# A change to a kernel

A Trainium2 kernel in Tile. Each change is traced through the code before it is run; then its result is given, and at the end why.

## The inputs

From the reference program:

~~~python
D_MODEL = 1024
BATCH = 1
SEQ = 1024
DEPTH = 1
N_MIXERS = 2
N_HGRN_LAYERS = (DEPTH + N_MIXERS - 1) // N_MIXERS
N_ATTN_LAYERS = (DEPTH - 1 + N_MIXERS - 1) // N_MIXERS
HGRN_HEAD_DIM = 128
HGRN_HEADS = D_MODEL // HGRN_HEAD_DIM
HGRN_CHUNK = 64
ATTN_HEADS = 16
ATTN_HEAD_DIM = D_MODEL // ATTN_HEADS
DILATED_GROUPS = ((128, 1), (512, 4), (2048, 16))
N_GROUPS = len(DILATED_GROUPS)
ATTN_BLOCK = 128
MLP_HIDDEN = 4 * D_MODEL
NORM_EPS = 1e-6
MIX_WIDTH = D_MODEL
CONV_WIDTH = MIX_WIDTH // 2
CONV_GROUPS = 8
CONV_K = 3
RET_WIDTH = MIX_WIDTH - CONV_WIDTH
RET_HEADS = 4
RET_HEAD_DIM = RET_WIDTH // RET_HEADS
RET_CHUNK = 128
ROPE_BASE = 10000.0
D_FF = 4 * D_MODEL
IN_COLS = 3 * CONV_WIDTH + 4 * RET_WIDTH
_drawn_inputs = setup_inputs
def setup_inputs(seed=0):
    out = dict(first_inputs(seed))
    for name, value in second_inputs(seed + 1).items():
        if name != "x":
            out[name + "_2"] = value
    return out
def setup_inputs(seed=0):
    import zlib
    import numpy as np
    out = dict(_drawn_inputs(seed))
    spreads = {}
    factors = {'hgrn_out_norm': 3.254, 'ret_norm_g_2': 3.215, 'norm_mlp': 2.721, 'conv_norm_g_2': 2.883}
    for name, (base, spread) in spreads.items():
        noise = np.random.default_rng([zlib.crc32(name.encode()), seed]).standard_normal(out[name].shape)
        drawn = base * np.exp(spread * noise) if base else spread * noise
        out[name] = __import__('jax').numpy.asarray(drawn.astype(out[name].dtype))
    for name, factor in factors.items():
        out[name] = (out[name] * factor).astype(out[name].dtype)
    return out
~~~

## The kernel

This version passes the check below. Parts that the changes do not touch are left out, as marked.

~~~python
from collections import defaultdict, deque
from contextlib import ExitStack
import numpy as np
import concourse.bacc as bacc
import concourse.bass as bass
import concourse.tile as tile
from concourse import mybir
from concourse.bass_utils import run_bass_kernel_spmd
F32 = mybir.dt.float32
F32R = mybir.dt.float32r
I32 = mybir.dt.int32
U8 = mybir.dt.uint8
AF = mybir.ActivationFunctionType
ALU = mybir.AluOpType
MUL, ADD, SUB, MAX = ALU.mult, ALU.add, ALU.subtract, ALU.max
AX = mybir.AxisListType
P = 128
T = 1024
D = 1024
KT = 8
HALF = 512
NCH = 8
EPS = 1e-6
HEAD_SCALE = float(np.float32(128.0) ** np.float32(-0.5))
N_SLOTS = 51
N_TMP = 6
N_LOOK = 2
N_SLABS = 204
LEVELS = (1, 2, 4, 8, 16, 32, 64)
C_IDENT, C_ONES = 0, 128
C_NMIX, C_NMLP, C_NFIN, C_LB, C_ONORM, C_N1, C_N2, C_FIN = (256 + 8 * i for i in range(8))
C_CW, C_CG, C_RG, C_ZETA, C_BLK = 320, 332, 336, 340, 344
C_N = 346
class Slots:
    def __init__(self, pool, n):
        self.pool = pool
        self.ready = deque(range(n))
        self.where = {}
        self.count = 0
    def get(self, name, dt=F32, shape=(P, T)):
        i = self.ready.popleft()
        self.count += 1
        t = self.pool.tile(list(shape), dt, tag=f"s{i}", name=f"{name}_{self.count}")
        self.where[id(t)] = (i, t)
        return t
    def put(self, *tiles):
        for t in tiles:
            self.ready.append(self.where.pop(id(t))[0])
class Kernel:
    def __init__(self, tc, ctx, x, w, consts, masks, tab, out):
        self.tc, self.nc = tc, tc.nc
        self.x_dram, self.w_dram, self.c_dram = x, w, consts
        self.m_dram, self.tab_dram, self.out_dram = masks, tab, out
        cp = ctx.enter_context(tc.tile_pool(name="consts", bufs=1))
        self.cp = cp
        self.sm = ctx.enter_context(tc.tile_pool(name="small", bufs=2))
        self.tp = ctx.enter_context(tc.tile_pool(name="tmp", bufs=N_TMP))
        self.slots = Slots(ctx.enter_context(tc.tile_pool(name="slots", bufs=1)), N_SLOTS)
        self.acc = ctx.enter_context(tc.tile_pool(name="acc", bufs=4, space=bass.MemoryType.PSUM))
        self.ps2 = ctx.enter_context(tc.tile_pool(name="ps2", bufs=4, space=bass.MemoryType.PSUM))
        self.slot = 0
        self.plan = defaultdict(list)
        self.n = 0
        self.stage = {}
        self.split = {}
        self.next_load = 0
        self.next_split = 0
        self.next_use = 0
        self.look = N_LOOK
    def nm(self, s):
        self.n += 1
        return f"{s}{self.n}"
    def tmp(self, shape=(P, HALF), dt=F32):
        return self.tp.tile(list(shape), dt, tag="tmp", name=self.nm("tmp"))
    def bank(self, shape=(P, HALF)):
        return self.ps2.tile(list(shape), F32, tag="ps2", name=self.nm("ps"))
    def accb(self):
        return self.acc.tile([P, HALF], F32, tag="acc", name=self.nm("acc"))
    def col(self, i, n=1):
        return self.cs[:, i:i + n]
    def at(self, delay, fn):
        self.plan[self.slot + delay].append(fn)
    def tick(self):
        for fn in self.plan.pop(self.slot, ()):
            fn()
        self.slot += 1
    def drain(self):
        while self.plan:
            self.tick()
    def load_next(self):
        i = self.next_load
        self.next_load += 1
        t = self.slots.get("w")
        self.nc.sync.dma_start(t, self.w_dram[i])
        self.stage[i] = t
    def split_next(self):
        i = self.next_split
        self.next_split += 1
        st = self.stage.pop(i)
        hi, lo = self.split_of(st)
        self.slots.put(st)
        self.split[i] = (hi, lo)
    def split_of(self, src):
        hi = self.slots.get("hi", F32R)
        lo = self.slots.get("lo", F32R)
        self.nc.scalar.copy(hi, src)
        self.nc.vector.tensor_tensor(lo, src, hi.bitcast(F32), op=SUB)
        return hi, lo
    def use(self, n=1):
        i = self.next_use
        self.next_use += n
        while self.next_split < min(i + n, N_SLABS):
            self.split_next()
        for _ in range(self.next_split, min(i + max(n, self.look + 1), N_SLABS)):
            self.at(1, self.split_next)
        while self.next_load < min(i + max(n, self.look + 1) + 2, N_SLABS):
            self.load_next()
        return [self.split.pop(j) for j in range(i, i + n)]
    def done(self, ws):
        for hi, lo in ws:
            self.slots.put(hi, lo)
    def mm3(self, ps, ah, al, bh, bl, start, stop):
        mm = self.nc.tensor.matmul
        mm(ps, lhsT=ah, rhs=bh, start=start, stop=False)
        mm(ps, lhsT=ah, rhs=bl, start=False, stop=False)
        mm(ps, lhsT=al, rhs=bh, start=False, stop=stop)
    def unit(self, w, src, half):
        hi, lo = w
        ps = self.accb()
        tk = slice(half * HALF, (half + 1) * HALF)
        for k in range(KT):
            xh, xl = src[k]
            c = slice(k * P, (k + 1) * P)
            self.mm3(ps, hi[:, c], lo[:, c], xh[:, tk], xl[:, tk], k == 0, k == KT - 1)
            if k == 3:
                self.tick()
        self.tick()
        return ps
    def unit_b(self, ws, src, pair, ps=None):
        if ps is None:
            ps = self.accb()
        for j in range(2):
            self.col_b(ws, src, 2 * pair + j, 0, KT, ps[:, j * 256:(j + 1) * 256])
            self.tick()
        return ps
    def col_b(self, ws, src, t, first, last, ps):
        for k in range(first, last):
            hi, lo = ws[k // 4]
            xh, xl = src[k]
            c = slice((k % 4) * 256, (k % 4 + 1) * 256)
            tk = slice(t * P, (t + 1) * P)
            self.mm3(ps, xh[:, tk], xl[:, tk], hi[:, c], lo[:, c], k == 0, k == KT - 1)
    def rsqrt(self, ss, n, scale, square=False, engine=None):
        ve = engine or self.nc.vector
        ms = self.sm.tile([P, n], F32, tag=f"ms{n}", name=self.nm("ms"))
        z = self.sm.tile([P, n], F32, tag=f"z{n}", name=self.nm("z"), bufs=4)
        t = self.sm.tile([P, n], F32, tag=f"t{n}", name=self.nm("t"))
        dv = self.nc.vector
        dv.tensor_scalar(ms, ss, scale, EPS, op0=MUL, op1=ADD)
        dv.tensor_scalar(z.bitcast(I32), ms.bitcast(I32), -0.5, 1597463007.0, op0=MUL, op1=ADD)
        for _ in range(3):
# ... lines 162 to 171 left out
        return z
    def square_in(self, xt, j, half, sqs, gain=1.0, engine=None):
        tk = slice(half * HALF, (half + 1) * HALF)
        if j == 0:
            self.nc.scalar.activation(sqs[:, tk], xt[:, tk], AF.Square, scale=gain)
        else:
            s = self.tmp()
            self.nc.scalar.activation(s, xt[:, tk], AF.Square, scale=gain)
            (engine or self.nc.vector).tensor_tensor(sqs[:, tk], sqs[:, tk], s, op=ADD)
    def split_x(self, xt, gain, u, half):
        tk = slice(half * HALF, (half + 1) * HALF)
        uh, ul = u
        self.nc.scalar.activation(uh[:, tk], xt[:, tk], AF.Copy, scale=gain)
        self.nc.vector.scalar_tensor_tensor(ul[:, tk], xt[:, tk], gain, uh[:, tk].bitcast(F32), op0=MUL, op1=SUB)
    def stats(self, sqs, half):
        ps = self.bank()
        for c in range(4):
            t0 = half * HALF + c * P
            self.nc.tensor.matmul(ps[:, c:c + 1], lhsT=sqs[:, t0:t0 + P], rhs=self.col(C_ONES), start=True, stop=True)
        return ps
    def spread(self, z, n):
        b = self.tmp()
        bv = b.rearrange("p (c k) -> p c k", k=P)[:, :n]
        self.nc.vector.tensor_copy(bv, z[:, :, None].to_broadcast([P, n, P]))
        return b
    def turn(self, b):
        ps = self.bank()
        for c in range(4):
            self.nc.tensor.matmul(ps[:, c * P:(c + 1) * P], lhsT=b[:, c * P:(c + 1) * P],
                                  rhs=self.ident, start=True, stop=True)
        return ps
    def norm_rows(self, sqs, half, rb, square=False, delay=2, then=None):
        ps = self.stats(sqs, half)
        z = self.rsqrt(ps[:, :4], 4, 1.0 / D, square)
        b = self.spread(z, 4)
        def fin():
            pr = self.turn(b)
            self.nc.scalar.copy(rb[:, half * HALF:(half + 1) * HALF], pr)
            if then is not None:
                then()
        self.at(delay, fin)
        return z
    def hgrn_scan(self, h, qf, kr, f, v):
        nc, S = self.nc, self.slots
        st = {}
        a = self.a_bufs[h % 2]
        a3 = a.rearrange("p (c t) -> p c t", t=P)
        def diag():
            for g in range(2):
                ps = self.bank()
                for c in range(4):
                    t = slice((4 * g + c) * P, (4 * g + c + 1) * P)
                    nc.tensor.matmul(ps[:, c * P:(c + 1) * P], lhsT=kr[:, t], rhs=qf[:, t], start=True, stop=True)
                nc.vector.copy_predicated(a[:, g * HALF:(g + 1) * HALF], self.masks[:, 7 * 512:8 * 512], ps)
            nc.vector.tensor_tensor(qf, qf, f, op=MUL)
            st["tot"] = f
            st["tots"] = S.get("tots")
            st["off"] = 0
# ... lines 230 to 254 left out
        def krt():
            st["krt"] = t = S.get("krt")
            self.transpose7(kr, t, None)
            S.put(kr)
        def states():
            st["s"] = s = S.get("s")
            self.states7(st["krt"], v, s, lambda c: st["tot"][:, c:c + 1])
            S.put(st["krt"], st["tots"])
        def outs():
            st["o"] = self.outputs(a3, v, qf, st["s"])
            S.put(v, qf, st["s"])
            st["os"] = self.head_norm(st["o"])
        def final():
            on = self.on[h] = S.get("on")
            self.turn_heads(st["os"], on, self.col(C_ONORM + h))
            S.put(st["os"])
# ... lines 271 to 276 left out
        self.at(14, final)
    def transpose7(self, src, dst, scale):
        for g in range(2):
            n = 4 - g
            ps = self.bank()
            for c in range(n):
                t = slice((4 * g + c) * P, (4 * g + c + 1) * P)
                self.nc.tensor.transpose(ps[:, c * P:(c + 1) * P], src[:, t], self.ident)
            o = dst[:, g * HALF:g * HALF + n * P]
            if scale is None:
                self.nc.scalar.copy(o, ps[:, :n * P])
            else:
                self.nc.scalar.activation(o, ps[:, :n * P], AF.Copy, scale=scale)
# ... lines 290 to 319 left out
    def head_norm(self, banks):
        nc = self.nc
        ss = self.sm.tile([P, 8], F32, tag="ss8", name=self.nm("ss"))
        for g, ps in enumerate(banks):
# ... lines 324 to 328 left out
        for g, ps in enumerate(banks):
# ... lines 330 to 333 left out
        return os_
    def turn_heads(self, os_, on, gain):
        for g in range(2):
            ps = self.bank()
            for c in range(4):
                t = slice((4 * g + c) * P, (4 * g + c + 1) * P)
                self.nc.tensor.transpose(ps[:, c * P:(c + 1) * P], os_[:, t], self.ident)
            self.nc.scalar.activation(on[:, g * HALF:(g + 1) * HALF], ps, AF.Copy, scale=gain)
    def times_rb(self, ps, half):
        z = self.tmp()
        self.nc.vector.tensor_tensor(z, ps, self.rb[:, half * HALF:(half + 1) * HALF], op=MUL)
        return z
    def gate(self, ps, half, on, yh, yl):
        nc = self.nc
        tk = slice(half * HALF, (half + 1) * HALF)
        z = self.times_rb(ps, half)
        sg = self.tmp()
        nc.scalar.activation(sg, z, AF.Sigmoid)
        nc.vector.tensor_tensor(z, z, sg, op=MUL)
        nc.vector.tensor_tensor(z, z, on[:, tk], op=MUL)
        nc.scalar.copy(yh[:, tk], z)
        nc.vector.tensor_tensor(yl[:, tk], z, yh[:, tk].bitcast(F32), op=SUB)
    def values(self, ps, pair, vs, zs):
        for j in range(2):
            self.values1(ps[:, j * 256:(j + 1) * 256], 2 * pair + j, vs, zs[pair // 2])
    def values1(self, ps, c, vs, z):
        for i in range(2):
            self.nc.scalar.activation(vs[i][:, c * P:(c + 1) * P], ps[:, i * P:(i + 1) * P],
                                      AF.Copy, scale=z[:, c % 4:c % 4 + 1])
    def run(self):
        nc, S = self.nc, self.slots
        self.cs = self.cp.tile([P, C_N], F32, name="cs")
# ... lines 366 to 368 left out
        self.next_load = 2
        def load_x(k, half):
            tk = slice(half * HALF, (half + 1) * HALF)
            nc.sync.dma_start(x[k][:, tk], self.x_dram[k, :, tk])
        def load_w(i):
            c = slice((i % 2) * HALF, (i % 2 + 1) * HALF)
            nc.sync.dma_start(wst[i // 2][:, c], self.w_dram[i // 2][:, c])
# ... lines 376 to 398 left out
        e = sm.tile([P, 8], F32, name="lb_e")
        d = sm.tile([P, 8], F32, name="lb_d")
        self.lb = sm.tile([P, 8], F32, name="lb")
        self.omlb = sm.tile([P, 8], F32, name="omlb")
        self.c1 = sm.tile([P, 8], F32, name="c1")
# ... lines 404 to 412 left out
        sqs = S.get("sqs")
        self.rb = S.get("rb")
# ... lines 415 to 417 left out
        ws = [(S.get("hi", F32R), S.get("lo", F32R)) for _ in range(2)]
# ... lines 419 to 429 left out
        self.next_split = self.next_use = 2
# ... lines 431 to 452 left out
        def second_half():
            zs[1] = self.norm_rows(sqs, 1, self.rb, delay=1)
            for p in range(2):
                self.values(bp[p], 2 + p, vs, zs)
            S.put(*x, sqs, mf)
# ... lines 458 to 501 left out
        for a in u:
            S.put(*a)
        x, u, st = self.project(y, None, C_NMLP)
        self.gg = sm.tile([P, 8], F32, name="gg")
        nc.vector.tensor_tensor(self.gg, self.col(C_NFIN, 8), self.col(C_N1, 8), op=MUL)
        x, u, st = self.mlp(x, u, st, True)
        x, u, st = self.mixer2(x, u, st)
        self.mlp(x, u, st, False)
    def project(self, y, x, gain):
        nc, S = self.nc, self.slots
        if x is None:
            x = [S.get("x") for _ in range(KT)]
            for k in range(KT):
                nc.sync.dma_start(x[k], self.x_dram[k])
        u = []
        sqs = S.get("sqs")
        r2 = S.get("r2")
        for j in range(KT):
            ws = self.use()
            for half in range(2):
                tk = slice(half * HALF, (half + 1) * HALF)
                ps = self.unit(ws[0], y, half)
                if half == 0:
                    u.append((S.get("uh", F32R), S.get("ul", F32R)))
                nc.vector.tensor_tensor(x[j][:, tk], ps, x[j][:, tk], op=ADD)
                self.split_x(x[j], self.col(gain + j), u[j], half)
                self.square_in(x[j], j, half, sqs)
            self.done(ws)
        for a in y:
            S.put(*a)
        self.at(1, lambda: self.norm_rows(sqs, 0, r2, square=True))
        def second():
            self.norm_rows(sqs, 1, r2, square=True)
            S.put(sqs)
        self.at(2, second)
        return x, u, r2
    def mlp(self, x, u, r2, first):
        nc, S = self.nc, self.slots
        un, sqs = [], None
        for q in range(4):
            hid = []
            for j in range(8):
                ws = self.use()
                hid.append((S.get("hh", F32R), S.get("hl", F32R)))
                hh, hl = hid[j]
                for half in range(2):
                    tk = slice(half * HALF, (half + 1) * HALF)
                    ps = self.unit(ws[0], u, half)
                    r = self.tmp()
                    nc.scalar.activation(r, ps, AF.Relu)
                    nc.vector.scalar_tensor_tensor(r, ps, 0.0, r, op0=MAX, op1=MUL)
                    nc.scalar.copy(hh[:, tk], r)
                    nc.vector.tensor_tensor(hl[:, tk], r, hh[:, tk].bitcast(F32), op=SUB)
                self.done(ws)
            if q == 3:
                for a in u:
                    S.put(*a)
                sqs = S.get("sqs")
                if not first:
                    return self.mlp_last(x, hid, r2, sqs)
                sqg = S.get("sqg")
            for j in range(8):
                ws = self.use()
                for half in range(2):
                    ps = self.unit(ws[0], hid, half)
                    if q == 3 and half == 0:
                        un.append((S.get("uh", F32R), S.get("ul", F32R)))
                    self.add_scaled(x[j], ps, r2, half)
                    if q == 3:
                        self.split_x(x[j], self.gg[:, j:j + 1], un[j], half)
                        self.square_in(x[j], j, half, sqs)
                        self.square_in(x[j], j, half, sqg, self.col(C_NFIN + j))
                self.done(ws)
            for a in hid:
                S.put(*a)
        S.put(r2)
        return x, un, (sqs, sqg)
    def add_scaled(self, xt, ps, r2, half):
        tk = slice(half * HALF, (half + 1) * HALF)
        t = self.tmp()
        self.nc.vector.tensor_tensor(t, ps, r2[:, tk], op=MUL)
        self.nc.vector.tensor_tensor(xt[:, tk], xt[:, tk], t, op=ADD)
    def mlp_last(self, x, hid, r2, sqs):
        nc, S = self.nc, self.slots
        ws = []
        mm = nc.tensor.matmul
        for t0, n in ((0, 512), (512, 256), (768, 256)):
            tk = slice(t0, t0 + n)
            for j in range(8):
                if t0 == 0:
                    ws.append(self.use()[0])
                hi, lo = ws[j]
                ps = self.accb()[:, :n]
                for k in range(KT):
                    xh, xl = hid[k]
                    c = slice(k * P, (k + 1) * P)
                    self.mm3(ps, hi[:, c], lo[:, c], xh[:, tk], xl[:, tk], k == 0, k == KT - 1)
                    if k == 3:
                        self.tick()
                self.tick()
                t = self.tmp((P, n))
                nc.vector.tensor_tensor(t, ps, r2[:, tk], op=MUL)
                nc.vector.tensor_tensor(x[j][:, tk], x[j][:, tk], t, op=ADD)
                if j == 0:
                    nc.scalar.activation(sqs[:, tk], x[j][:, tk], AF.Square)
                else:
                    sq = self.tmp((P, n))
                    nc.scalar.activation(sq, x[j][:, tk], AF.Square)
                    if j < 7:
                        nc.vector.tensor_tensor(sqs[:, tk], sqs[:, tk], sq, op=ADD)
            st = {}
            m = n // P
            def stat(t0=t0, m=m, sq=sq, st=st):
                ps = self.bank()
                for c in range(m):
                    o = ps[:, c:c + 1]
                    mm(o, lhsT=sqs[:, t0 + c * P:t0 + (c + 1) * P], rhs=self.col(C_ONES), start=True, stop=False)
                    mm(o, lhsT=sq[:, c * P:(c + 1) * P], rhs=self.col(C_ONES), start=False, stop=True)
                st["b"] = self.spread(self.rsqrt(ps[:, :m], m, 1.0 / D), m)
            def store(tk=tk, n=n, m=m, st=st):
                ps = self.bank()
                for c in range(m):
                    mm(ps[:, c * P:(c + 1) * P], lhsT=st["b"][:, c * P:(c + 1) * P], rhs=self.ident,
                       start=True, stop=True)
                for j in range(8):
                    o = self.tmp((P, n))
                    nc.vector.scalar_tensor_tensor(o, x[j][:, tk], self.col(C_FIN + j), ps[:, :n], op0=MUL, op1=MUL)
                    nc.sync.dma_start(self.out_dram[j, :, tk], o)
            self.at(1, stat)
            self.at(3, store)
        self.drain()
    def mixer2(self, x, u, sqs):
        nc, S = self.nc, self.slots
        self.rb = rb = S.get("rb")
        rx = S.get("rx")
        cos, sin, dx = S.get("cos"), S.get("sin"), S.get("dx")
# ... lines 638 to 642 left out
        def rotate(half):
            tk = slice(half * HALF, (half + 1) * HALF)
            for t in (cos, sin):
                nc.vector.tensor_tensor(t[:, tk], t[:, tk], rb[:, tk], op=MUL)
        def st(half):
# ... lines 648 to 650 left out
            m = self.sm.tile([P, 4], F32, tag="m4", name=self.nm("m"))
# ... lines 652 to 658 left out
            def fin():
                nc.scalar.copy(rb[:, tk], self.turn(b))
                nc.scalar.copy(rx[:, tk], self.turn(b1))
                rotate(half)
                if half == 1:
                    S.put(*sqs)
                    for j in range(KT):
                        self.at(2 + j, lambda j=j: normed(j))
            self.at(2, fin)
        def normed(j):
            nc.vector.scalar_tensor_tensor(x[j], x[j], self.col(C_NFIN + j), rx, op0=MUL, op1=MUL)
            if j == KT - 1:
                S.put(rx)
# ... lines 672 to 727 left out
        for j in range(4):
# ... lines 729 to 734 left out
            self.done(ws)
            S.put(on[j])
        self.drain()
        S.put(rb, dx)
        for a in u:
            S.put(*a)
        return self.project(y, x, C_N2)
    def conv_norm(self, i, yc, half, y):
        nc, S = self.nc, self.slots
        tk = slice(half * HALF, (half + 1) * HALF)
        sq = self.tmp()
        nc.scalar.activation(sq, yc[:, tk], AF.Square)
        st = {}
        def stat():
            ps = self.bank()
            for c in range(4):
                nc.tensor.matmul(ps[:, 2 * c:2 * c + 2], lhsT=sq[:, c * P:(c + 1) * P], rhs=self.col(C_BLK, 2),
                                 start=True, stop=True)
            z = self.rsqrt(ps[:, :8], 8, 1.0 / 64)
            b = st["b"] = self.tmp()
            nc.vector.tensor_copy(b.rearrange("p (c k) -> p c k", k=64), z[:, :, None].to_broadcast([P, 8, 64]))
        def fin():
            ps = self.turn(st["b"])
            if half == 0:
                y[i] = (S.get("yh", F32R), S.get("yl", F32R))
            yh, yl = y[i]
            nc.vector.scalar_tensor_tensor(yc[:, tk], ps, self.col(C_CG + i), yc[:, tk], op0=MUL, op1=MUL)
            nc.scalar.copy(yh[:, tk], yc[:, tk])
            nc.vector.tensor_tensor(yl[:, tk], yc[:, tk], yh[:, tk].bitcast(F32), op=SUB)
            if half == 1:
                S.put(yc)
        self.at(1, stat)
        self.at(3, fin)
    def retention(self, h, q, k, v, dx):
        nc, S = self.nc, self.slots
        st = {}
# ... lines 771 to 786 left out
        def kt():
            st["kt"] = t = S.get("kt")
            self.transpose7(k, t, self.col(C_ZETA + h))
            S.put(k)
        def states():
            s = st["s"] = S.get("s")
            self.states7(st["kt"], v, s, lambda c: cd)
            S.put(st["kt"])
        def outs():
            o = self.outputs(st["a"].rearrange("p (c t) -> p c t", t=P), v, q, st["s"])
            S.put(v, q, st["s"], st["a"])
            st["os"] = self.head_norm(o)
        def final():
            on = self.on[h] = S.get("on")
            self.turn_heads(st["os"], on, self.col(C_RG + h))
            S.put(st["os"])
# ... lines 803 to 807 left out
def shape_tables():
# ... lines 809 to 815 left out
    half = 64
# ... lines 817 to 833 left out
    return masks.reshape(P, 448), tab, zeta, blk
def slabs(w):
    return w.reshape(8, P, -1, P).transpose(2, 1, 0, 3).reshape(-1, P, 1024)
def slabs2(w):
    return w.reshape(2, 4, P, -1, 256).transpose(3, 0, 2, 1, 4).reshape(-1, P, 1024)
def kernel(**inputs):
# ... lines 840 to 842 left out
    sq, sf, sg = slabs(wi[:, :1024]), slabs(wi[:, 1024:2048]), slabs(wi[:, 3072:])
# ... lines 844 to 847 left out
    w += list(sg) + list(slabs(a["hgrn_w_out"][0]))
    def mlp(w1, w2):
        s1, r = slabs(w1), []
        for q in range(4):
            r += list(s1[8 * q:8 * q + 8]) + list(slabs(w2[1024 * q:1024 * (q + 1)]))
        return r
    w += mlp(a["mlp_w1"][0], a["mlp_w2"][0])
    z = a["w_in_2"]
    cb, cc, ch = (slabs(z[:, 512 * i:512 * (i + 1)]) for i in range(3))
    rq, rk, rg = (slabs(z[:, 1536 + 512 * i:1536 + 512 * (i + 1)]) for i in (0, 1, 3))
# ... lines 858 to 862 left out
    w += list(rg) + list(slabs(a["w_out_2"]))
    w += mlp(a["w_up_2"], a["w_down_2"])
    w = np.stack(w)
    assert w.shape[0] == N_SLABS
# ... lines 867 to 869 left out
        np.eye(P, dtype=f32), np.ones((P, P), f32),
# ... lines 871 to 874 left out
    xt = np.ascontiguousarray(a["x"][0].T).reshape(KT, P, T)
    nc = bacc.Bacc("TRN2", target_bir_lowering=False, num_devices=1, dynamic_dma_scratch_size=1024)
    arrays, args = {}, []
    for name, v in (("x", xt), ("w", w), ("consts", consts), ("masks", masks), ("tab", tab)):
        v = np.ascontiguousarray(v)
        arrays[f"in_{name}"] = v
        args.append(nc.dram_tensor(f"in_{name}", v.shape, mybir.dt.from_np(v.dtype), kind="ExternalInput").ap())
    args.append(nc.dram_tensor("out_y", (KT, P, T), F32, kind="ExternalOutput").ap())
# ... lines 883 to 890 left out
~~~

## The check

Each version is built for the chip and then run in the instruction-level simulator with its race detector on. The run must end, and the outputs must be finite and agree with the reference within bounds. A version can fail by a data race, a semaphore race, a deadlock, NaN or inf, wrong values, a read of memory that it has not written, or a refusal by the build. The simulator fills memory that was never written with NaN and refuses most reads of bytes that still belong to an earlier tile. Tile gives a tile its slot at its first write; tiles of one tag take their slots in the order in which the code first writes them, while other ready work may be reordered; a deadlock over slots is found when the kernel is built. The race detector takes semaphore waits and drains, with what follows from them, as order. Queue order serves between TensorE's matmuls and transposes, except in the row-tile case below; on another engine it does not order a compute instruction's write after an earlier compute instruction's read, whatever the distance. It also counts as data races, when nothing orders them, two engines on one PSUM bank and 32-partition quadrant, reads included; two matmuls from different row tiles of one tiling mode into one bank and quadrant; and two Pool instructions in which different Q7 cores both read or both write the same 16 partitions, the cores being counted from each operand's start partition. A wait on an engine's compute instruction covers its earlier compute instructions. Most reads of SBUF or PSUM bytes last written under another tensor's name are refused, padding included.

## Change 1, to the kernel above

~~~diff
--- before.py
+++ after.py
@@ -22,10 +22,12 @@
 NCH = 8
 EPS = 1e-6
 HEAD_SCALE = float(np.float32(128.0) ** np.float32(-0.5))
-N_SLOTS = 51
-N_TMP = 6
+N_SLOTS = 50
+N_TMP = 8
 N_LOOK = 2
 N_SLABS = 204
+FIRST_MLP, SECOND_MLP = 40, 140
+MLP_SLABS = 64
 LEVELS = (1, 2, 4, 8, 16, 32, 64)
 C_IDENT, C_ONES = 0, 128
 C_NMIX, C_NMLP, C_NFIN, C_LB, C_ONORM, C_N1, C_N2, C_FIN = (256 + 8 * i for i in range(8))
@@ -38,10 +40,13 @@
         self.where = {}
         self.count = 0
     def get(self, name, dt=F32, shape=(P, T)):
+        if not self.ready:
+            from collections import Counter
+            raise RuntimeError(f"{name} {Counter(n for _, _, n in self.where.values())}")
         i = self.ready.popleft()
         self.count += 1
         t = self.pool.tile(list(shape), dt, tag=f"s{i}", name=f"{name}_{self.count}")
-        self.where[id(t)] = (i, t)
+        self.where[id(t)] = (i, t, name)
         return t
     def put(self, *tiles):
         for t in tiles:
@@ -67,6 +72,8 @@
         self.next_split = 0
         self.next_use = 0
         self.look = N_LOOK
+        self.limit = FIRST_MLP
+        self.dram = ctx.enter_context(tc.tile_pool(name="dram", bufs=1, space=bass.MemoryType.DRAM))
     def nm(self, s):
         self.n += 1
         return f"{s}{self.n}"
@@ -81,8 +88,9 @@
     def at(self, delay, fn):
         self.plan[self.slot + delay].append(fn)
     def tick(self):
-        for fn in self.plan.pop(self.slot, ()):
-            fn()
+        while self.slot in self.plan:
+            for fn in self.plan.pop(self.slot):
+                fn()
         self.slot += 1
     def drain(self):
         while self.plan:
@@ -93,6 +101,9 @@
         t = self.slots.get("w")
         self.nc.sync.dma_start(t, self.w_dram[i])
         self.stage[i] = t
+    def load_to(self, n):
+        while self.next_load < n:
+            self.load_next()
     def split_next(self):
         i = self.next_split
         self.next_split += 1
@@ -109,11 +120,11 @@
     def use(self, n=1):
         i = self.next_use
         self.next_use += n
-        while self.next_split < min(i + n, N_SLABS):
+        while self.next_split < min(i + n, self.limit):
             self.split_next()
-        for _ in range(self.next_split, min(i + max(n, self.look + 1), N_SLABS)):
+        for _ in range(self.next_split, min(i + max(n, self.look + 1), self.limit)):
             self.at(1, self.split_next)
-        while self.next_load < min(i + max(n, self.look + 1) + 2, N_SLABS):
+        while self.next_load < min(i + max(n, self.look + 1) + 2, self.limit + 2):
             self.load_next()
         return [self.split.pop(j) for j in range(i, i + n)]
     def done(self, ws):
@@ -501,113 +512,376 @@
         S.put(self.masks, *self.a_bufs, self.rb)
         for a in u:
             S.put(*a)
-        x, u, st = self.project(y, None, C_NMLP)
+        sp, us, rb = self.project(y, None, C_NMLP, True)
         self.gg = sm.tile([P, 8], F32, name="gg")
         nc.vector.tensor_tensor(self.gg, self.col(C_NFIN, 8), self.col(C_N1, 8), op=MUL)
-        x, u, st = self.mlp(x, u, st, True)
-        x, u, st = self.mixer2(x, u, st)
-        self.mlp(x, u, st, False)
-    def project(self, y, x, gain):
+        x, u, st = self.mlp(sp, us, rb, True)
+        sp, us, rb = self.mixer2(x, u, st)
+        self.mlp(sp, us, rb, False)
+    PARTS = {"P1": ("A11", "B11"), "P2": ("A12", "B21"), "P3": ("S4", "B22"), "P4": ("A22", "T4"),
+             "P5": ("S1", "T1"), "P6": ("S2", "T2"), "P7": ("S3", "T3")}
+    def hilo(self, dst_hi, dst_lo, src, engine=None):
+        self.nc.scalar.copy(dst_hi, src)
+        (engine or self.nc.vector).tensor_tensor(dst_lo, src, dst_hi.bitcast(F32), op=SUB)
+    def expand(self, st, names, engines, full_lo=None):
+        S = self.slots
+        H = HALF
+        b0, b1 = slice(0, H), slice(H, 2 * H)
+        e = engines
+        def blocks(key, pair, tiles):
+            for n, c in zip(pair, (b0, b1)):
+                st[n] = (tiles[0][:, c], tiles[1][:, c])
+            st[key] = tiles
+        def two(key, src, pair, engine=None):
+            t = (S.get("hi", F32R), S.get("lo", F32R))
+            self.hilo(t[0], t[1], src, engine)
+            blocks(key, pair, t)
+        def one(key, src, name):
+            t = S.get("hl", F32R)
+            self.hilo(t[:, b0], t[:, b1], src)
+            st[name] = (t[:, b0], t[:, b1])
+            st[key] = (t,)
+        if names == "A":
+            def full():
+                two("k_full", st["1"], ("A11", "A12"), full_lo)
+            def sums_f():
+                f = st["f"] = S.get("f")
+                e[0].tensor_tensor(f[:, b0], st["2"][:, b0], st["2"][:, b1], op=ADD)
+                e[1].tensor_tensor(f[:, b1], f[:, b0], st["1"][:, b0], op=SUB)
+            def sums_g():
+                g = st["g"] = S.get("g")
+                e[2].tensor_tensor(g[:, b0], st["1"][:, b0], st["2"][:, b0], op=SUB)
+                e[3].tensor_tensor(g[:, b1], st["1"][:, b1], st["f"][:, b1], op=SUB)
+            def split_f():
+                two("k_f", st["f"], ("S1", "S2"))
+                S.put(st["f"])
+            def split_g():
+                two("k_g", st["g"], ("S3", "S4"))
+                S.put(st["g"])
+            def single():
+                one("k_one", st["2"][:, b1], "A22")
+        else:
+            def full():
+                two("k_full", st["2"], ("B21", "B22"), full_lo)
+            def sums_f():
+                f = st["f"] = S.get("f")
+                e[0].tensor_tensor(f[:, b0], st["1"][:, b1], st["1"][:, b0], op=SUB)
+                e[1].tensor_tensor(f[:, b1], st["2"][:, b1], f[:, b0], op=SUB)
+            def sums_g():
+                g = st["g"] = S.get("g")
+                e[2].tensor_tensor(g[:, b0], st["2"][:, b1], st["1"][:, b1], op=SUB)
+                e[3].tensor_tensor(g[:, b1], st["2"][:, b0], st["f"][:, b1], op=SUB)
+            def split_f():
+                two("k_f", st["f"], ("T1", "T2"))
+                S.put(st["f"])
+            def split_g():
+                two("k_g", st["g"], ("T3", "T4"))
+                S.put(st["g"])
+            def single():
+                one("k_one", st["1"][:, b0], "B11")
+        def drop():
+            S.put(st["1"], st["2"])
+        return dict(full=full, sums_f=sums_f, sums_g=sums_g, split_f=split_f, split_g=split_g,
+                    single=single, drop=drop)
+    STEPS = ("full", "sums_f", "sums_g", "single", "split_f", "split_g")
+    def expand_at(self, s, offsets, before=None):
+        left = [4]
+        def step(n):
+            if n == "full" and before is not None:
+                before()
+            s[n]()
+            if n not in ("split_f", "split_g"):
+                left[0] -= 1
+                if not left[0]:
+                    s["drop"]()
+        for n, o in zip(self.STEPS, offsets):
+            self.at(o, lambda n=n: step(n))
+    def prep_w(self, i, offsets, full_lo=None):
+        st = {}
+        p = self.nc.gpsimd
+        def before():
+            st["1"], st["2"] = self.stage.pop(i), self.stage.pop(i + 1)
+        self.expand_at(self.expand(st, "A", (p, p, p, p), full_lo), offsets, before)
+        return st
+    ORDER = ("P1", "P2", "P3", "P5", "P6", "P7", "P4")
+    W_FREE = {"P2": ("k_full",), "P6": ("k_f",), "P7": ("k_g",), "P4": ("k_one",)}
+    B_FREE = {"P1": ("k_one",), "P3": ("k_full",), "P6": ("k_f",), "P4": ("k_g",)}
+    def group(self, w, bs, c0, out, free):
+        for n, name in enumerate(self.ORDER):
+            an, bn = self.PARTS[name]
+            ps = self.accb() if n % 2 == 0 else self.bank()
+            ah, al = w[an]
+            for k, b in enumerate(bs):
+                c = slice(c0 + k * P, c0 + (k + 1) * P)
+                bh, bl = b[bn]
+                self.mm3(ps, ah[:, c], al[:, c], bh, bl, k == 0, k == len(bs) - 1)
+            for sets, table in free:
+                for key in table.get(name, ()):
+                    for st in sets:
+                        self.slots.put(*st[key])
+            self.tick()
+            out(name, ps)
+    def project(self, y, x, gain, first):
         nc, S = self.nc, self.slots
-        if x is None:
-            x = [S.get("x") for _ in range(KT)]
-            for k in range(KT):
-                nc.sync.dma_start(x[k], self.x_dram[k])
-        u = []
+        xs = [None] * KT
         sqs = S.get("sqs")
-        r2 = S.get("r2")
-        for j in range(KT):
-            ws = self.use()
-            for half in range(2):
-                tk = slice(half * HALF, (half + 1) * HALF)
-                ps = self.unit(ws[0], y, half)
-                if half == 0:
-                    u.append((S.get("uh", F32R), S.get("ul", F32R)))
-                nc.vector.tensor_tensor(x[j][:, tk], ps, x[j][:, tk], op=ADD)
-                self.split_x(x[j], self.col(gain + j), u[j], half)
-                self.square_in(x[j], j, half, sqs)
-            self.done(ws)
-        for a in y:
-            S.put(*a)
-        self.at(1, lambda: self.norm_rows(sqs, 0, r2, square=True))
-        def second():
-            self.norm_rows(sqs, 1, r2, square=True)
-            S.put(sqs)
-        self.at(2, second)
-        return x, u, r2
-    def mlp(self, x, u, r2, first):
-        nc, S = self.nc, self.slots
-        un, sqs = [], None
-        for q in range(4):
-            hid = []
-            for j in range(8):
+        sp = [self.dram.tile([P, T], F32, name=self.nm("xs"), tag=f"xs{j}") for j in range(KT)]
+        us = [{} for _ in range(4)]
+        n = 0
+        v, p = nc.vector, nc.gpsimd
+        base = (SECOND_MLP, FIRST_MLP)[first]
+        self.look = 1
+        for kp in range(4):
+            for j in (kp, kp + 4):
+                if x is None:
+                    xs[j] = S.get("x")
+                    nc.sync.dma_start(xs[j], self.x_dram[j])
+                else:
+                    xs[j] = x[j]
                 ws = self.use()
-                hid.append((S.get("hh", F32R), S.get("hl", F32R)))
-                hh, hl = hid[j]
+                if j == 7:
+                    self.w0 = self.prep_w(base, (0, 4, 4, 4, 5, 5))
                 for half in range(2):
                     tk = slice(half * HALF, (half + 1) * HALF)
-                    ps = self.unit(ws[0], u, half)
-                    r = self.tmp()
-                    nc.scalar.activation(r, ps, AF.Relu)
-                    nc.vector.scalar_tensor_tensor(r, ps, 0.0, r, op0=MAX, op1=MUL)
-                    nc.scalar.copy(hh[:, tk], r)
-                    nc.vector.tensor_tensor(hl[:, tk], r, hh[:, tk].bitcast(F32), op=SUB)
+                    ps = self.unit(ws[0], y, half)
+                    if j == 7 and half == 1:
+                        for a in y:
+                            S.put(*a)
+                    nc.vector.tensor_tensor(xs[j][:, tk], ps, xs[j][:, tk], op=ADD)
+                    self.square_in(xs[j], n, half, sqs)
                 self.done(ws)
-            if q == 3:
-                for a in u:
-                    S.put(*a)
-                sqs = S.get("sqs")
-                if not first:
-                    return self.mlp_last(x, hid, r2, sqs)
-                sqg = S.get("sqg")
-            for j in range(8):
-                ws = self.use()
+                n += 1
+            self.blocks_of_u(kp, xs, sp, gain, us[kp])
+        rb = S.get("rb")
+        def stats():
+            self.norm_rows(sqs, 0, rb)
+            self.norm_rows(sqs, 1, rb)
+            S.put(sqs)
+        self.at(1, stats)
+        return sp, us, rb
+    def blocks_of_u(self, kp, xs, sp, gain, st):
+        nc, S = self.nc, self.slots
+        v, p = nc.vector, nc.gpsimd
+        s = self.expand(st, "B", (p, p, p, p) if kp < 3 else (p, v, p, v))
+        def scaled():
+            for n, j in (("1", kp), ("2", kp + 4)):
+                st[n] = S.get("us")
+                nc.scalar.activation(st[n], xs[j], AF.Copy, scale=self.col(gain + j))
+                nc.scalar.dma_start(sp[j], xs[j])
+                S.put(xs[j])
+        if kp < 3:
+            self.expand_at(s, (0, 0, 1, 1, 2, 2), scaled)
+        else:
+            scaled()
+            for n in ("sums_f", "single", "full", "sums_g", "split_f", "split_g", "drop"):
+                s[n]()
+    def mlp(self, sp, us, rb, first):
+        nc, S = self.nc, self.slots
+        v, p = nc.vector, nc.gpsimd
+        base = (SECOND_MLP, FIRST_MLP)[first]
+        hid = [self.dram.tile([P, T], F32, name=self.nm("hid"), tag=f"hid{j}") for j in range(32)]
+        eighth = {}
+        x = [None] * KT
+        w_next = self.w0
+        def load_hid(e, kp):
+            st = eighth.setdefault(e, [{}, {}])[kp]
+            for n, j in (("1", 4 * e + kp), ("2", 4 * e + 2 + kp)):
+                st[n] = S.get("h")
+                nc.sync.dma_start(st[n], hid[j])
+        def blocks_of_hid(e, kp, offsets):
+            self.expand_at(self.expand(eighth[e][kp], "B", (p, p, p, p), p if kp == 0 else None), offsets)
+        def load_x(g):
+            for j in (g, g + 4):
+                x[j] = S.get("x")
+                nc.sync.dma_start(x[j], sp[j])
+        def hidden(i):
+            st = {}
+            def emit(r, h, ps, other):
+                tk = slice(h * HALF, (h + 1) * HALF)
+                t = self.tmp()
+                v.tensor_tensor(t, ps, other, op=ADD)
+                v.scalar_tensor_tensor(t, t, 0.0, rb[:, tk], op0=MAX, op1=MUL)
+                nc.scalar.activation(t, t, AF.Square)
+                nc.scalar.dma_start(hid[2 * i + r][:, tk], t)
+            def out(name, ps):
+                if name == "P1":
+                    st["p1"] = self.tmp()
+                    nc.scalar.copy(st["p1"], ps)
+                elif name == "P2":
+                    emit(0, 0, ps, st["p1"])
+                elif name in ("P3", "P5"):
+                    st[name] = ps
+                elif name == "P6":
+                    u2 = st["u2"] = self.tmp()
+                    v.tensor_tensor(u2, ps, st["p1"], op=ADD)
+                    t = self.tmp()
+                    v.tensor_tensor(t, st["P5"], u2, op=ADD)
+                    emit(0, 1, st["P3"], t)
+                elif name == "P7":
+                    u3 = st["u3"] = self.tmp()
+                    v.tensor_tensor(u3, ps, st["u2"], op=ADD)
+                    emit(1, 1, st["P5"], u3)
+                else:
+                    emit(1, 0, ps, st["u3"])
+            return out
+        for i in range(16):
+            w = w_next
+            free = [([w], self.W_FREE)]
+            w_next = self.prep_w(base + 2 * i + 2, (1, 1, 2, 3, 4, 5))
+            self.at(0, lambda n=base + 2 * i + 4: self.load_to(n))
+            if i == 15:
+                free.append((us, self.B_FREE))
+                load_hid(0, 0)
+                load_hid(0, 1)
+                blocks_of_hid(0, 0, (2, 0, 1, 1, 4, 6))
+                blocks_of_hid(0, 1, (3, 1, 2, 2, 4, 6))
+                self.at(5, lambda: [load_x(g) for g in range(4)])
+            self.group(w, us, 0, hidden(i), free)
+        S.put(rb)
+        accs = []
+        def sums(e, g):
+            if e == 0:
+                accs.append((S.get("acc"), S.get("acc")))
+            a, b = accs[g]
+            A, B = slice(0, HALF), slice(HALF, T)
+            own = {"P1": a[:, A], "P6": a[:, B], "P7": b[:, A], "P5": b[:, B]}
+            res = {"P2": x[g][:, A], "P3": x[g][:, B], "P4": x[g + 4][:, A]}
+            def out(name, ps):
+                if name in own and e == 0:
+                    nc.scalar.copy(own[name], ps)
+                else:
+                    t = own.get(name, res.get(name))
+                    v.tensor_tensor(t, ps, t, op=ADD)
+            return out
+        base2 = base + 32
+        tail = dict(hs=[None] * 4, ws=[None] * 4)
+        def tail_w(i):
+            st = self.stage.pop(base2 + 28 + i)
+            tail["ws"][i] = self.split_of(st)
+            S.put(st)
+        def tail_load(k):
+            tail[k] = S.get("h")
+            nc.sync.dma_start(tail[k], hid[28 + k])
+        def tail_h(k):
+            tail["hs"][k] = self.split_of(tail[k])
+            S.put(tail.pop(k))
+        for d in range(14):
+            e = d // 2
+            w = w_next
+            if d < 13:
+                w_next = self.prep_w(base2 + 2 * d + 2, (8, 8, 9, 10, 11, 12), p)
+                self.at(3, lambda n=base2 + 2 * d + 4: self.load_to(n))
+            if d % 2 == 0 and e < 6:
+                self.at(12, lambda e=e: load_hid(e + 1, 0))
+                self.at(16, lambda e=e: load_hid(e + 1, 1))
+                self.at(14, lambda e=e: blocks_of_hid(e + 1, 0, (3, 1, 2, 3, 9, 12)))
+                self.at(17, lambda e=e: blocks_of_hid(e + 1, 1, (6, 3, 4, 5, 8, 10)))
+            if d == 12:
+                for k in range(4):
+                    self.at(6 + 4 * k, lambda k=k: tail_load(k))
+                    self.at(9 + 4 * k, lambda k=k: tail_h(k))
+            if d == 13:
+                self.at(0, lambda: self.load_to(base2 + 30))
+                self.at(6, lambda: tail_w(0))
+                self.at(7, lambda: tail_w(1))
+                self.at(8, lambda: self.load_to(base2 + 32))
+                self.at(12, lambda: tail_w(2))
+                self.at(14, lambda: tail_w(3))
+            for q in range(2):
+                g = 2 * (d % 2) + q
+                free = []
+                if q == 1:
+                    free.append(([w], self.W_FREE))
+                if g == 3:
+                    free.append((eighth[e], self.B_FREE))
+                self.group(w, eighth[e], q * 256, sums(e, g), free)
+        combine = lambda g: self.combine(x, accs, g)
+        if first:
+            return self.mlp_first_end(x, combine, tail, base2 + 32)
+        self.mlp_last(x, combine, tail)
+    def combine(self, x, accs, g):
+        S = self.slots
+        v, p = self.nc.vector, self.nc.gpsimd
+        a, b = accs[g]
+        A, B = slice(0, HALF), slice(HALF, T)
+        p1, u2, u3, p5 = a[:, A], a[:, B], b[:, A], b[:, B]
+        x1, x2 = x[g], x[g + 4]
+        def first():
+            p.tensor_tensor(x1[:, A], x1[:, A], p1, op=ADD)
+            v.tensor_tensor(u2, u2, p1, op=ADD)
+            v.tensor_tensor(u3, u3, u2, op=ADD)
+            v.tensor_tensor(x2[:, A], x2[:, A], u3, op=ADD)
+        def second():
+            v.tensor_tensor(u2, u2, p5, op=ADD)
+            p.tensor_tensor(x1[:, B], x1[:, B], u2, op=ADD)
+            v.tensor_tensor(u3, u3, p5, op=ADD)
+            v.tensor_tensor(x2[:, B], x2[:, B], u3, op=ADD)
+            S.put(a, b)
+        return first, second
+    def tail_unit(self, tail, j, tk, n):
+        g = j % 4
+        hi, lo = tail["ws"][2 * (g // 2) + j // 4]
+        ps = self.accb()[:, :n]
+        for k in range(4):
+            xh, xl = tail["hs"][k]
+            c0 = (k // 2) * HALF + (g % 2) * 256 + (k % 2) * P
+            c = slice(c0, c0 + P)
+            self.mm3(ps, hi[:, c], lo[:, c], xh[:, tk], xl[:, tk], k == 0, k == 3)
+        self.tick()
+        return ps
+    def mlp_first_end(self, x, combine, tail, nxt):
+        nc, S = self.nc, self.slots
+        sqs, sqg = S.get("sqs"), S.get("sqg")
+        un = [None] * KT
+        self.limit = SECOND_MLP
+        self.look = N_LOOK
+        self.next_split = self.next_use = nxt
+        n = 0
+        for g in range(4):
+            first, second = combine(g)
+            first()
+            second()
+            if g == 2:
+                self.at(0, lambda: self.load_to(nxt + 2))
+            if g == 3:
+                self.at(0, self.split_next)
+                self.at(2, self.split_next)
+                self.at(3, lambda: self.load_to(nxt + 3))
+            for j in (g, g + 4):
                 for half in range(2):
-                    ps = self.unit(ws[0], hid, half)
-                    if q == 3 and half == 0:
-                        un.append((S.get("uh", F32R), S.get("ul", F32R)))
-                    self.add_scaled(x[j], ps, r2, half)
-                    if q == 3:
-                        self.split_x(x[j], self.gg[:, j:j + 1], un[j], half)
-                        self.square_in(x[j], j, half, sqs)
-                        self.square_in(x[j], j, half, sqg, self.col(C_NFIN + j))
-                self.done(ws)
-            for a in hid:
-                S.put(*a)
-        S.put(r2)
+                    tk = slice(half * HALF, (half + 1) * HALF)
+                    ps = self.tail_unit(tail, j, tk, HALF)
+                    if half == 0:
+                        un[j] = (S.get("uh", F32R), S.get("ul", F32R))
+                    nc.vector.tensor_tensor(x[j][:, tk], x[j][:, tk], ps, op=ADD)
+                    self.split_x(x[j], self.gg[:, j:j + 1], un[j], half)
+                    self.square_in(x[j], n, half, sqs, engine=nc.gpsimd)
+                    self.square_in(x[j], n, half, sqg, self.col(C_NFIN + j))
+                n += 1
+            if g % 2:
+                self.done(tail["ws"][g - 1:g + 1])
+        self.done(tail["hs"])
         return x, un, (sqs, sqg)
-    def add_scaled(self, xt, ps, r2, half):
-        tk = slice(half * HALF, (half + 1) * HALF)
-        t = self.tmp()
-        self.nc.vector.tensor_tensor(t, ps, r2[:, tk], op=MUL)
-        self.nc.vector.tensor_tensor(xt[:, tk], xt[:, tk], t, op=ADD)
-    def mlp_last(self, x, hid, r2, sqs):
+    def mlp_last(self, x, combine, tail):
         nc, S = self.nc, self.slots
-        ws = []
         mm = nc.tensor.matmul
+        sqs = S.get("sqs")
+        steps = [combine(g) for g in range(4)]
         for t0, n in ((0, 512), (512, 256), (768, 256)):
             tk = slice(t0, t0 + n)
-            for j in range(8):
-                if t0 == 0:
-                    ws.append(self.use()[0])
-                hi, lo = ws[j]
-                ps = self.accb()[:, :n]
-                for k in range(KT):
-                    xh, xl = hid[k]
-                    c = slice(k * P, (k + 1) * P)
-                    self.mm3(ps, hi[:, c], lo[:, c], xh[:, tk], xl[:, tk], k == 0, k == KT - 1)
-                    if k == 3:
-                        self.tick()
-                self.tick()
-                t = self.tmp((P, n))
-                nc.vector.tensor_tensor(t, ps, r2[:, tk], op=MUL)
-                nc.vector.tensor_tensor(x[j][:, tk], x[j][:, tk], t, op=ADD)
-                if j == 0:
+            for i, j in enumerate((0, 4, 1, 5, 2, 6, 3, 7)):
+                if t0 == 0 and i % 2 == 0:
+                    steps[j][0]()
+                ps = self.tail_unit(tail, j, tk, n)
+                if t0 == 0 and i % 2 == 1:
+                    steps[j - 4][1]()
+                nc.vector.tensor_tensor(x[j][:, tk], x[j][:, tk], ps, op=ADD)
+                if i == 0:
                     nc.scalar.activation(sqs[:, tk], x[j][:, tk], AF.Square)
                 else:
                     sq = self.tmp((P, n))
                     nc.scalar.activation(sq, x[j][:, tk], AF.Square)
-                    if j < 7:
+                    if i < 7:
                         nc.vector.tensor_tensor(sqs[:, tk], sqs[:, tk], sq, op=ADD)
             st = {}
             m = n // P
@@ -627,8 +901,8 @@
                     o = self.tmp((P, n))
                     nc.vector.scalar_tensor_tensor(o, x[j][:, tk], self.col(C_FIN + j), ps[:, :n], op0=MUL, op1=MUL)
                     nc.sync.dma_start(self.out_dram[j, :, tk], o)
-            self.at(1, stat)
-            self.at(3, store)
+            self.at(2, stat)
+            self.at(5, store)
         self.drain()
     def mixer2(self, x, u, sqs):
         nc, S = self.nc, self.slots
@@ -735,10 +1009,10 @@
             self.done(ws)
             S.put(on[j])
         self.drain()
-        S.put(rb, dx)
+        S.put(rb)
         for a in u:
             S.put(*a)
-        return self.project(y, x, C_N2)
+        return self.project(y, x, C_N2, False)
     def conv_norm(self, i, yc, half, y):
         nc, S = self.nc, self.slots
         tk = slice(half * HALF, (half + 1) * HALF)
@@ -784,6 +1058,8 @@
             xi = dx[:, 512 + h * P:512 + (h + 1) * P]
             nc.vector.tensor_tensor(q.rearrange("p (c t) -> p c t", t=P), q.rearrange("p (c t) -> p c t", t=P),
                                     xi[:, None, :].to_broadcast([P, NCH, P]), op=MUL)
+            if h == 3:
+                S.put(dx)
         def kt():
             st["kt"] = t = S.get("kt")
             self.transpose7(k, t, self.col(C_ZETA + h))
@@ -845,12 +1121,11 @@
     w = []
     for p in range(4):
         w += [sv[2 * p], sv[2 * p + 1], sf[2 * p], sq[2 * p], sf[2 * p + 1], sq[2 * p + 1]]
-    w += list(sg) + list(slabs(a["hgrn_w_out"][0]))
+    pairs = [0, 4, 1, 5, 2, 6, 3, 7]
+    w += list(sg) + [slabs(a["hgrn_w_out"][0])[j] for j in pairs]
     def mlp(w1, w2):
-        s1, r = slabs(w1), []
-        for q in range(4):
-            r += list(s1[8 * q:8 * q + 8]) + list(slabs(w2[1024 * q:1024 * (q + 1)]))
-        return r
+        w2 = w2.reshape(8, 2, 2, P, 2, 2, 2, P)
+        return list(slabs(w1)) + list(w2.transpose(0, 5, 4, 3, 1, 6, 2, 7).reshape(32, P, 1024))
     w += mlp(a["mlp_w1"][0], a["mlp_w2"][0])
     z = a["w_in_2"]
     cb, cc, ch = (slabs(z[:, 512 * i:512 * (i + 1)]) for i in range(3))
@@ -860,7 +1135,7 @@
         w += [rq[h], rk[h]]
     for i in range(4):
         w += [cc[i], ch[i], cb[i]]
-    w += list(rg) + list(slabs(a["w_out_2"]))
+    w += list(rg) + [slabs(a["w_out_2"])[j] for j in pairs]
     w += mlp(a["w_up_2"], a["w_down_2"])
     w = np.stack(w)
     assert w.shape[0] == N_SLABS
~~~

### Trace

1. The diff, hunk by hunk.
- Constants: `N_SLOTS` 51→50, `N_TMP` 6→8 (tag `tmp`), slab bases 40 and 140.
- `Slots.get`: raises when `ready` is empty.
- `__init__`: `self.limit`, a DRAM pool.
- `tick`: also runs work planned at delay 0 during the tick.
- `load_to`, `use`: splits stop at `limit`, loads at `limit + 2`.
- `expand`, `expand_at`, `prep_w`, `group`: seven products per group, banks alternating between `acc` and `ps2`, sums on GpSimd.
- `project`, `blocks_of_u`: spill `xs` to DRAM `sp`, build `us`, new tile `rb`.
- `mlp`: `hid` in DRAM, `rb` read in `emit`, `accs`, `tail`.
- `combine`, `tail_unit`, `mlp_first_end`, `mlp_last`: delays 1, 3 → 2, 5.
- `mixer2`, `retention`: `S.put(dx)` moves.
- Host: slab order `pairs`, new `w2` layout.

Parts of `run`, `mixer2`, `retention`, `rsqrt` and `kernel` are left out and are not guessed at.

2. SBUF space. Before: 51·4096 + 6·2048 = 221184 bytes per partition. After: 50·4096 + 8·2048 = 204800 + 16384 = 221184. The total is unchanged.

3. Are slabs 40 and 41 staged when `prep_w(base, ...)` pops them? At `j == 7`, `use` has i = 39 and `look = 1`. It loads up to `min(39 + 2 + 2, 42) = 42` and splits below 40. Both are staged and unsplit. In the hidden loop `load_to(base + 2*i + 4)` is at delay 0 and `full` pops `base+2i+2`, `base+2i+3` at delay 1. For i = 15 these are 72 and 73, the first two down slabs. The pops succeed.

4. Does `get` run dry in `project`? Each `us[kp]` holds 2 + 1 + 2 + 2 = 7 slots. At j = 3 of the first call: `y` 16, `sqs` 1, `us[0..1]` 14, `xs` 3, `ws` 2, staged 3, which gives 39. Tick 0 adds `full` and `f` (42). Tick 1 adds `g` and `single`, drops 2, and splits slab 39 (43). Tick 2 splits `f` and `g`, with a peak of 46. At j = 7 `full` again reaches 46, then `y` returns 16. The second call holds one more `x`, about 47. Both stay under 50, counting printed holders only.

5. The same question in the down loop, ticks counted from an even d. Base: `x` 8, `accs` 8, `eighth[e]` 14, `w` 7, total 37. Tick 12 loads 2 (39), tick 15 `f` (40), tick 16 two loads and `g` (43). Tick 17 has `load_to` 2, `full` 2, `single` 1 (at most 48) and drops 2. Tick 20 gives 47. P1 of g = 3 frees 2, tick 21 gives 46. P2 frees 2, tick 22 adds 4 (48). P3 frees 4. The peak found is 48.

6. The algebra. For weights: S1 = A21 + A22, S2 = S1 − A11, S3 = A11 − A21, S4 = A12 − S2. For activations: T1 = B12 − B11, T2 = B22 − T1, T3 = B22 − B12, T4 = B21 − T2. `out` forms P1+P2, then u2 = P1+P6, P3+P5+u2, u3 = u2+P7, P5+u3, P4+u3. With T4 carrying this sign, the last sum is correct as an addition. `emit` computes `(max(t,0)·rb)²`, and `norm_rows(sqs, h, rb)` is called without `square`, so the factor is squared once. The formulas are consistent.

7. Are `w0`'s blocks defined when group 0 looks them up? Call s the slot at the `prep_w` call for j = 7, offsets (0,4,4,4,5,5). Two `unit` calls tick s … s+3, so `self.slot = s+4` when `project` ends; `blocks_of_u(3, ...)` calls its steps directly and does not tick. P1 needs A11 (tick s). P2 needs A12 (tick s). P3 needs S4, made by `split_g` at s+5, which is the tick after P2's matmuls. Every lookup is met.

8. Who writes `rb` before its first read? `rb = S.get("rb")` is a new tile. Its only writer is `fin` in `norm_rows`: `self.nc.scalar.copy(rb[:, half * HALF:(half + 1) * HALF], pr)`, planned by `self.at(delay, fin)` with `delay=2`. The reader is `v.scalar_tensor_tensor(t, t, 0.0, rb[:, tk], op0=MAX, op1=MUL)` in `emit`.
- `self.at(1, stats)` at slot s+4 plans `stats` for s+5.
- `mlp` does not tick before `self.group(w, us, 0, hidden(0), free)`.
- P1: matmuls, tick s+4, `out("P1")` copies `p1`.
- P2: matmuls, tick s+5 runs `stats`. `self.slot` is still s+5 inside the tick, so both `fin` calls are planned for s+7. Then `out("P2")` calls `emit(0, 0, ps, st["p1"])`, which reads `rb[:, 0:512]`.
- P3: tick s+6. P5: tick s+7, where `fin` first writes `rb`.

The read is traced two ticks before any write. Dependencies follow the traced order, so the reader has no producer to wait for, and the later copy is a write after that read. The slot came from `ready` after use by earlier tiles, so its bytes were last written under another name. The old code read `r2` only in `add_scaled`, more than 32 ticks after its write; the new read is at the second tick. No printed line closes this. It recurs in the second MLP, since `project` ends the same way.

9. The later emits of group 0 (P6, P7, P4) come after tick s+7 and read written halves. For i ≥ 1 `rb` is complete.

10. DRAM reads. `load_hid(0, kp)` at i = 15 reads `hid[0..3]`, written for i = 0, 1. `tail_load(k)` reads `hid[28..31]`, written by i = 14, 15. `load_x` reads `sp[j]`, written in `scaled`. All are pool tiles with the write traced first, so Tile draws the read-after-write edge.

11. Operands. In the changed code GpSimd receives only tiles in SBUF: `expand`, `combine`, and `square_in` with `s` from `tmp`. The Trainium skill, "PSUM — Partial Sum Buffer", bars GpSimd from PSUM and allows VectorE one PSUM tensor input. In `emit(0, 1, st["P3"], t)` and `emit(1, 1, st["P5"], u3)` the second input is a `tmp` tile. All GpSimd operands start at partition 0 with 128 partitions, so each Q7 core keeps its own 16. GpSimd writing an `F32R` output (`full_lo = p`) is new; the Trainium skill does not say whether that is refused, so it stays open.

12. PSUM pools. Per group, `acc` takes P1, P3, P6, P4 and `ps2` takes P2, P5, P7. P3 is held until `out("P6")`, P5 until `out("P7")`. In group 0 `ps2` also serves two `stats` banks and two `turn` banks, each released by a reader traced before the next P-product on that pool needs it. Each product has its own bank with `start` on k = 0. No cycle appears.

13. `mlp_last`. `steps[j][0]` runs before the units of j and j+4 on columns 0:512, and `steps[j-4][1]` touches columns 512:1024 before the later token blocks. `stat` at +2 reads `sq` after a few new `tmp` tiles, fewer than 8. `store` at +5 reads `st["b"]` before its eight `o` tiles. The order holds.

14. Weighing. Step 8 is a fault fixed by the traced order, independent of schedule, and it is met in the first group of the first MLP. It should show as a read of `rb` bytes that were not yet written under that name. A build refusal, from the `F32R` GpSimd output, from unseen slot holders, or from the read of a tile without a slot, is possible but does not follow from the printed lines. The forecast is a refused read of unwritten or stale memory.

Verdict before the run: it reads memory that it has not written, or goes out of bounds (chance of passing: 4 in 100).

### Result

The version read memory that it had not written, or went out of bounds.

~~~text
RuntimeError: Attempt to read data for sbuf tensor rb_296_5087 (id: 471) accessed memory that's potentially conflicting with
  - yl_201_4103 (line 48, 
~~~

## Trying a fix

Step 8 found this fault: the refused tile `rb_296_5087` is the `rb` that `emit` reads two ticks before `fin` writes it, and its bytes still belong to `yl_201_4103`. The message is cut after that tile's `line 48`. The write has to be traced before `out("P2")`.

~~~diff
--- before.py
+++ after.py
@@ -655,8 +655,8 @@
         rb = S.get("rb")
         def stats():
-            self.norm_rows(sqs, 0, rb)
-            self.norm_rows(sqs, 1, rb)
+            self.norm_rows(sqs, 0, rb, delay=1)
+            self.norm_rows(sqs, 1, rb, delay=1)
             S.put(sqs)
-        self.at(1, stats)
+        self.at(0, stats)
         return sp, us, rb
     def blocks_of_u(self, kp, xs, sp, gain, st):
~~~

`stats` now runs in P1's tick, s+4, and both `fin` calls in P2's tick, s+5, before `out("P2")` reads `rb`. Both calls of `project` are covered. `sqs` returns one tick earlier, so the slot peak does not grow. `ps2` takes two statistics banks, P2, then two turns; the fifth waits only for `rsqrt`'s read, which needs no later matmul. A value fault or a premature `S.put(dx)` among unseen lines could still have been hidden. Chance of passing: 80 in 100.

The patched version passed the check.

The run confirms that writing both halves of `rb` before `out("P2")` removes the refusal; the patched version was not run on a chip. The patch cures the fault, and `hidden` keeps its code. It gives up distance: in the traced order only P2's matmuls now stand between the statistics and the `turn` matmuls, where those of P3 and P5 stood before. Calling `norm_rows` with `delay=0` at the end of `project` would, by the code, serve too; no run tested it.

## Why change 1 failed

The rule comes from the code and the message: reads and writes count in the order the code traces them, and most reads of bytes last written under another tensor's name are refused, as this one was.

In the passing kernel `r2` had the same kind of deferred write, but its first reader, `add_scaled`, came 30 ticks later.

By the code a chip would be harmed too: `hid[0][:, 0:512]` would be scaled by leftover bytes instead of the norm factor (not run).

The trace in hindsight. Step 8 decided it, with the real cause, and its ticks recount correctly. One sentence in it is false twice. "read `r2` only in `add_scaled`": `mlp_last` read it too. "more than 32 ticks after its write": with e the slot at the end of the old `project`, half 0 was written at e+3 and first read after tick e+33, which is 30 ticks.

Steps 4 and 5 rested on left-out slot holders. Step 5 is one short at tick 12: the old `k_one` is held until P4, so the count there is 40, not 39; this does not change the peak of 48. The first run reached the simulator, so the build neither ran out of slots nor refused the GpSimd `F32R` output left open in step 11. The trace named no second fault, and the patched version showed none; the recurrence in the second MLP is closed by the same lines, since both MLPs take `rb` from `project`.

To carry over. When a change moves a consumer earlier and the producer is planned through nested `self.at` delays, add up the delays and count ticks on the first trip, to see that the write is traced before the first read of a freshly taken slot.
